# A change to a kernel

A Trainium2 kernel in Tile. Each change is traced through the code before it is run; then its result is given, and at the end why.

## The inputs

From the reference program:

~~~python
D_MODEL = 1024
BATCH = 1
SEQ = 256
DEPTH = 2
N_A_LAYERS = DEPTH // 2
N_B_LAYERS = DEPTH - N_A_LAYERS
HEAD_DIM = 64
A_HEADS = D_MODEL // (2 * HEAD_DIM)
A_VDIM = 2 * HEAD_DIM
A_QK_WIDTH = A_HEADS * 2 * HEAD_DIM
A_V_WIDTH = A_HEADS * A_VDIM
B_HEADS = D_MODEL // HEAD_DIM
B_WIDTH = B_HEADS * HEAD_DIM
FFN_HIDDEN = 256 * ((8 * D_MODEL // 3 + 255) // 256)
BLOCK_Q = 128
NUM_BUCKETS = 32
MAX_DISTANCE = 128
N_MOD = 9
EPS = 1e-6
DEPTH_2 = 1
N_MEM = 256
SC_WIDTH = D_MODEL
SC_KERNEL = 3
CF_WIDTH = D_MODEL
CF_KERNEL = 31
XA_HEADS = 4
XA_HEAD_DIM = D_MODEL // XA_HEADS
PEER_HEADS = 8
PEER_NKEYS = 128
PEER_TOPK = 16
PEER_QDIM = 256
PEER_HALF = PEER_QDIM // 2
PEER_EXPERTS = PEER_NKEYS * PEER_NKEYS
PEER_CHUNK = 128
IN_COLS = 3 * SC_WIDTH + 2 * CF_WIDTH + 2 * D_MODEL
_drawn_inputs = setup_inputs
def setup_inputs(seed=0):
    out = dict(first_inputs(seed))
    for name, value in second_inputs(seed + 1).items():
        if name != "x":
            out[name + "_2"] = value
    return out
def setup_inputs(seed=0):
    import zlib
    import numpy as np
    out = dict(_drawn_inputs(seed))
    spreads = {}
    factors = {'norm_g': 3.036,
     'a_lambda': 4.542,
     'a_subln_g': 3.97,
     'kv_ada_b': 3.365,
     'kv_norm_g': 4.913,
     'cf_b_pw1_2': 4.069,
     'cf_conv_b_2': 2.688,
     'cf_ln_g_2': 3.91,
     'cf_ln_b_2': 4.441,
     'cf_b_pw2_2': 3.095,
     'norm_xa_g_2': 8.0,
     'norm_mem_g_2': 7.204,
     'final_norm_g_2': 8.036,
     'norm_peer_g_2': 8.0,
     'peer_u_2': 2.673}
    for name, (base, spread) in spreads.items():
        noise = np.random.default_rng([zlib.crc32(name.encode()), seed]).standard_normal(out[name].shape)
        drawn = base * np.exp(spread * noise) if base else spread * noise
        out[name] = __import__('jax').numpy.asarray(drawn.astype(out[name].dtype))
    for name, factor in factors.items():
        out[name] = (out[name] * factor).astype(out[name].dtype)
    return out
~~~

## The kernel

This version passes the check below. Parts that the changes do not touch are left out, as marked.

~~~python
import math
from contextlib import ExitStack, nullcontext
import numpy as np
import concourse.bass as bass
import concourse.tile as tile
from concourse import mybir
from concourse._compat import with_exitstack
F32 = mybir.dt.float32
F32R = mybir.dt.float32r
BF16 = mybir.dt.bfloat16
U32 = mybir.dt.uint32
AF = mybir.ActivationFunctionType
ALU = mybir.AluOpType
PSUM = bass.MemoryType.PSUM
D = 1024
T = 256
KT = 8
FH = 2816
FKT = FH // 128
EPS = 1e-6
BIG = 1e30
NEG = -3.0e38
NB = 32
LAM0 = 0.8 - 0.6 * math.exp(-0.3 * 0)
VEC = {}
_n = 0
for _name, _cnt in (
    ("norm_g", 48), ("ada_b", 144), ("kv_ada_b", 16), ("kv_norm_g", 8), ("final_g", 8),
    ("norm_mix_g_2", 8), ("cf_b_pw1_2", 16), ("sc_conv_w_2", 24), ("cf_conv_w_2", 248),
    ("cf_conv_b_2", 8), ("cf_ln_g_2", 8), ("cf_ln_b_2", 8), ("cf_b_pw2_2", 8),
    ("norm_xa_g_2", 8), ("norm_mem_g_2", 8), ("norm_peer_g_2", 8), ("a_subln_g", 1),
):
    VEC[_name] = (_n, _cnt)
    _n += _cnt
NVEC = _n
def t5_bucket(rel):
    n = np.maximum(rel, 0)
    me = NB // 2
    nf = np.maximum(n, 1).astype(np.float32)
    large = me + (np.log(nf / me) / math.log(128 / me) * (NB - me)).astype(np.int32)
    return np.where(n < me, n, np.minimum(large, NB - 1))
@with_exitstack
def forward(ctx: ExitStack, tc: tile.TileContext, io, out, tap=None):
    nc = tc.nc
    pe, act, dve, pool, sync = nc.tensor, nc.scalar, nc.vector, nc.gpsimd, nc.sync
    const = ctx.enter_context(tc.tile_pool(name="const", bufs=1))
    xp = ctx.enter_context(tc.tile_pool(name="xp", bufs=1))
    hp = ctx.enter_context(tc.tile_pool(name="hp", bufs=1))
    ps = ctx.enter_context(tc.tile_pool(name="ps", bufs=4, space=PSUM))
    wkp = [None]
    BANKS = {"mm": 3, "lg": 2, "pt": 1, "po": 2}
    def bank(tag, shape):
        return ps.tile(shape, F32, tag=tag, name=tag, bufs=BANKS[tag])
    def mm_bank(shape):
        return bank("mm", shape)
    def work(tag, shape, dt=F32, bufs=2, pool_=None):
        return (pool_ or wkp[0]).tile(shape, dt, tag=tag, name=tag, bufs=bufs)
    cst = const.tile([128, 4, 128], F32, name="cst")
    vec = const.tile([128, NVEC], F32, name="vec")
    xT = xp.tile([128, KT, T], F32, name="xT")
    ones = const.tile([128, 128], F32, name="ones")
    eps_c = const.tile([128, 1], F32, name="eps_c")
    dve.memset(ones, 1.0)
    dve.memset(eps_c, EPS)
    ident, flip, tri, iota = (cst[:, i, :] for i in range(4))
    def v(name, i=0, n=1):
        c = VEC[name][0] + i
        return vec[:, c:c + n]
    class Weights:
        def __init__(self, pool_, raw_bufs, bufs):
            self.p, self.rb, self.b = pool_, raw_bufs, bufs
            self.raw = None
        def pieces(self, src, n=2048):
            raw = self.p.tile([128, 2048], F32, tag="raw", name="raw", bufs=self.rb)
            sync.dma_start(out=raw[:, :n], in_=src)
            o = 0
            while o < n:
                m = min(1024, n - o)
                yield self.split(raw[:, o:o + m], m)
                o += m
        def split(self, r, m):
            hi = self.p.tile([128, 1024], F32R, tag="whi", name="whi", bufs=self.b)
            lo = self.p.tile([128, 1024], F32R, tag="wlo", name="wlo", bufs=self.b)
            act.activation(hi[:, :m], r, AF.Copy)
            dve.tensor_tensor(lo[:, :m], r, hi[:, :m], op=ALU.subtract)
            return hi, lo
    background = []
    rate = [1.0, 0.0]
    def step(n=1):
        for _ in range(n):
            while background:
                try:
                    next(background[0])
                    break
                except StopIteration:
                    background.pop(0)
    def tick():
        rate[1] += rate[0]
        while rate[1] >= 1.0:
            rate[1] -= 1.0
            step()
    def mm3(o, a, b, start, stop):
        pe.matmul(o, a[0], b[0], start=start, stop=False)
        pe.matmul(o, a[0], b[1], start=False, stop=False)
        pe.matmul(o, a[1], b[0], start=False, stop=stop)
    def sl(pair, *idx):
        return pair[0][idx], pair[1][idx]
    def blk(piece, k, n=128):
        return piece[0][:, k * n:(k + 1) * n], piece[1][:, k * n:(k + 1) * n]
    def split_into(pair_hi, pair_lo, src, func=AF.Copy, **kw):
        act.activation(pair_hi, src, func, **kw)
        dve.tensor_tensor(pair_lo, src, pair_hi, op=ALU.subtract)
    class Stat:
        def __init__(self):
            self.ps = bank("po", [128, 2, 128])
            self.acc = None
            self.k = 0
        def add(self, ap):
            sq = work("sq", [128, T], bufs=3)
            act.activation(sq, ap, AF.Square)
            self.k += 1
            if self.k == KT:
                for t in range(2):
                    ts = slice(t * 128, t * 128 + 128)
                    pe.matmul(self.ps[:, t, :], self.acc[:, ts], ones, start=True, stop=False)
                    pe.matmul(self.ps[:, t, :], sq[:, ts], ones, start=False, stop=True)
            elif self.acc is None:
                self.acc = sq
            else:
                acc = work("sqa", [128, T], bufs=2)
                pool.tensor_tensor(acc, self.acc, sq, op=ALU.add)
                self.acc = acc
        def rstd(self):
            r = work("rstd", [128, 2], bufs=2)
            act.activation(r, self.ps[:, :, 0], AF.Sqrt, scale=1.0 / D, bias=eps_c)
            dve.reciprocal(r, r)
            return r
    def along_row(r):
        o = bank("pt", [128, T])
        for t in range(2):
            pe.matmul(o[:, t * 128:(t + 1) * 128], r[:, t:t + 1].to_broadcast([128, 128]), ident,
                      start=True, stop=True)
        return o
    def normed(src, r, a, b=None, pool_=None, tag="h"):
        p_ = pool_ or hp
        r = along_row(r)
        hi = p_.tile([128, KT, T], F32R, tag=tag + "hi", name="hi")
        lo = p_.tile([128, KT, T], F32R, tag=tag + "lo", name="lo")
        for k in range(KT):
            t = work("nt", [128, T], bufs=3)
            dve.scalar_tensor_tensor(t, src[:, k, :], a[:, k:k + 1], r, op0=ALU.mult, op1=ALU.mult)
            if b is None:
                split_into(hi[:, k, :], lo[:, k, :], t)
            else:
                act.activation(hi[:, k, :], t, AF.Identity, bias=b[:, k:k + 1])
                dve.scalar_tensor_tensor(lo[:, k, :], t, b[:, k:k + 1], hi[:, k, :],
                                         op0=ALU.add, op1=ALU.subtract)
        return hi, lo
    def fm_pair(p0, p1, h):
        o = [mm_bank([128, T]), mm_bank([128, T])]
        for k in range(KT):
            for oo, pp in zip(o, (p0, p1)):
                mm3(oo, blk(pp, k), sl(h, slice(None), k), k == 0, k == KT - 1)
        return o
    def fm_one(p, h):
        o = mm_bank([128, T])
        for k in range(KT):
            mm3(o, blk(p, k), sl(h, slice(None), k), k == 0, k == KT - 1)
        return o
    def proj_fm(W, name, h, consume, c0=0, c1=None, first=False):
        src = io[name]
        for c in range(c0, src.shape[0] if c1 is None else c1):
            it = W.pieces(src[c])
            if first and c == c0:
                for i, o in enumerate(fm_pair(next(it), next(it), h)):
                    consume(2 * c + i, o)
                tick()
                continue
            for i, p in enumerate(it):
                consume(2 * c + i, fm_one(p, h))
            tick()
    def proj_tm(W, src, h, dst):
        o = [mm_bank([128, T]), mm_bank([128, T])]
        it = W.pieces(src)
        for half in range(2):
            p = next(it)
            for kk in range(4):
                k = half * 4 + kk
                for t in range(2):
                    mm3(o[t], sl(h, slice(None), k, slice(t * 128, t * 128 + 128)),
                        blk(p, kk, 256), k == 0, k == KT - 1)
        for t in range(2):
            act.activation(dst[:, t, :], o[t], AF.Copy)
        tick()
    wsk = ExitStack()
    wp = wsk.enter_context(tc.tile_pool(name="wp", bufs=1))
    wkp[0] = wsk.enter_context(tc.tile_pool(name="wk", bufs=1))
    W = Weights(wp, 3, 4)
    xkv = wsk.enter_context(tc.tile_pool(name="xkv", bufs=1))
    xa_k = xkv.tile([128, KT, T], F32, name="xa_k")
    xa_v = xkv.tile([128, 2, D], F32, name="xa_v")
    first = ExitStack()
    adap = first.enter_context(tc.tile_pool(name="adap", bufs=1))
    msk = ExitStack()
    memp = msk.enter_context(tc.tile_pool(name="memp", bufs=1))
    memT = memp.tile([128, KT, T], F32, name="memT")
    sync.dma_start(out=memT, in_=io["memT"])
    sync.dma_start(out=vec, in_=io["vec"])
    sync.dma_start(out=cst, in_=io["cst"])
    cb = adap.tile([128, D], F32, name="cb")
    sync.dma_start(out=cb, in_=bass.AP(tensor=io["c"].tensor, offset=io["c"].offset, ap=[[0, 128], [1, D]]))
    act.activation(cb, cb, AF.Silu)
    mods = {}
    gate = [None]
    def after_gate():
        return tc.issue_after(gate[0].ins) if gate[0] is not None else nullcontext()
    def ada_part(src, chunk0, bias, name):
        acc = const.tile([128, KT], F32, name=f"acc_{name}")
        for c in range(4):
            raw = adap.tile([128, 2, D], F32, tag="araw", name="araw", bufs=2)
            sync.dma_start(out=raw, in_=src[chunk0 + c])
            for i in range(2):
                junk = adap.tile([128, D], BF16, tag="junk", name="junk", bufs=1)
                with after_gate():
                  dve.tensor_tensor_reduce(
                    out=junk, in0=raw[:, i, :], in1=cb, scale=1.0, scalar=0.0,
                    op0=ALU.mult, op1=ALU.add, accum_out=acc[:, 2 * c + i:2 * c + i + 1])
            if c < 3:
                yield
        m = const.tile([128, KT], F32, name=f"mod_{name}")
        dve.tensor_tensor(m, acc, bias, op=ALU.add)
        kind = name[-3:-1]
        if kind == "sc":
            g = v("kv_norm_g", 0, 8) if name[0] == "k" else v(
                "norm_g", (int(name[0]) * 3 + int(name[-1]) - 1) * 8, 8)
            dve.scalar_tensor_tensor(m, m, 1.0, g, op0=ALU.add, op1=ALU.mult)
        elif kind == "gt" and name[-1] != "2":
            dve.tensor_scalar(m, m, 0.5, None, op0=ALU.mult)
        mods[name] = m
        yield
    def ada_all():
        parts = [f"{k}{n}" for n in (1, 2, 3) for k in ("sh", "sc", "gt")]
        for layer in range(2):
            if layer == 1:
                for i, nm in enumerate(("k_sh1", "k_sc1")):
                    yield from ada_part(io["kv_ada"], 4 * i, v("kv_ada_b", 8 * i, 8), nm)
            for i, nm in enumerate(parts):
                yield from ada_part(io[f"ada{layer}"], 4 * i, v("ada_b", 72 * layer + 8 * i, 8),
                                    f"{layer}_{nm}")
    ada = ada_all()
    background.append(ada)
    def mod(name):
        while name not in mods:
            next(ada)
        return mods[name]
    st = Stat()
    for k in range(KT):
        st.add(memT[:, k, :])
    hm = normed(memT, st.rstd(), v("norm_mem_g_2", 0, 8))
    msk.close()
    sync.dma_start(out=xT, in_=io["xT"])
    def xa_k_evac(n, o):
        act.activation(xa_k[:, n, :], o, AF.Copy)
    proj_fm(W, "w_xk", hm, xa_k_evac, first=True)
    for c in range(4):
        proj_tm(W, io["w_xv"][c], hm, xa_v[:, :, c * 256:(c + 1) * 256])
    rate[0] = 0.73
    st = Stat()
    for k in range(KT):
        st.add(xT[:, k, :])
    last = [None]
    def residual(n, o, s, st):
        last[0] = dve.scalar_tensor_tensor(xT[:, n, :], o, s, xT[:, n, :], op0=ALU.mult, op1=ALU.add)
        st.add(xT[:, n, :])
    def ffn(f, h, gate):
        with tc.tile_pool(name="ff", bufs=1) as fp:
            ghi = fp.tile([128, FKT, T], F32R, name="ghi")
            glo = fp.tile([128, FKT, T], F32R, name="glo")
            src = io[f"ffn_in{f}"]
            for j in range(FKT):
                it = W.pieces(src[j])
                if j == 0:
                    og, ou = fm_pair(next(it), next(it), h)
                else:
                    og = fm_one(next(it), h)
                    ou = fm_one(next(it), h)
                sg = work("sil", [128, T], bufs=2)
                act.activation(sg, og, AF.Silu)
                pr = work("pr", [128, T], bufs=2)
                dve.tensor_tensor(pr, sg, ou, op=ALU.mult)
                split_into(ghi[:, j, :], glo[:, j, :], pr)
                tick()
            s = mod(gate)
            st = Stat()
            src = io[f"ffn_out{f}"]
            def stream():
                for c in range(src.shape[0]):
                    for p in W.pieces(src[c]):
                        for k in range(8):
                            yield blk(p, k)
                    tick()
            wb = stream()
            for n in range(KT):
                o = mm_bank([128, T])
                for k in range(FKT):
                    mm3(o, next(wb), (ghi[:, k, :], glo[:, k, :]), k == 0, k == FKT - 1)
                residual(n, o, s[:, n:n + 1], st)
        return st
    h = normed(xT, st.rstd(), mod("0_sc1"), mod("0_sh1"))
    st = ffn(0, h, "0_gt1")
    if tap:
        tap("x_ffn0", xT)
    rate[0] = 0.0
    with tc.tile_pool(name="aa", bufs=1) as ap_:
        h = normed(xT, st.rstd(), mod("0_sc2"), mod("0_sh2"))
        V = ap_.tile([128, 2, D], F32, name="V")
        TB = ap_.tile([128, 8, 256], F32, name="TB")
        oh = ap_.tile([32, 384], F32, tag="w", name="oh", bufs=2)
        rb = ap_.tile([32, 8], F32, name="rb")
        sync.dma_start(out=oh, in_=io["t5"])
        sync.dma_start(out=rb, in_=io["rel_bias"])
        mrow = ap_.tile([8, 384], F32, tag="wT", name="mrow", bufs=2)
        pool.memset(mrow[:, 0:256], 0.0)
        pool.memset(mrow[:, 256:384], BIG)
        pf = bank("lg", [8, 384])
        pe.matmul(pf, rb, oh, start=True, stop=True)
        gneg = ap_.tile([8, 384], F32, tag="w", name="gneg", bufs=2)
        dve.scalar_tensor_tensor(gneg, pf, -1.0, mrow, op0=ALU.mult, op1=ALU.add)
        TF = ap_.tile([128, 8, 256], F32, tag="ohi", name="TF")
        for hd in range(8):
            s_ = gneg[hd:hd + 1, :]
            sync.dma_start(out=TF[:, hd, :],
                           in_=bass.AP(tensor=s_.tensor, offset=s_.offset,
                                       ap=[list(s_.ap[0]), [1, 128], [1, 256]]))
        for q in range(4):
            pb = bank("lg", [128, 2, 256])
            pe.matmul(pb, flip, TF[:, 2 * q:2 * q + 2, :], start=True, stop=True)
            act.activation(TB[:, 2 * q:2 * q + 2, :], pb, AF.Copy)
        lamb = ap_.tile([128, 4, 64], F32, name="lamb")
        la = io["a_lambda"]
        sync.dma_start(out=lamb, in_=bass.AP(tensor=la.tensor, offset=la.offset, ap=[[0, 128], [64, 4], [1, 64]]))
        lj = ap_.tile([128, 64], F32, name="lj")
        ls = ap_.tile([128, 2], F32, name="ls")
        for i in range(2):
            dve.tensor_tensor_reduce(out=lj, in0=lamb[:, 2 * i, :], in1=lamb[:, 2 * i + 1, :], scale=1.0,
                                     scalar=0.0, op0=ALU.mult, op1=ALU.add, accum_out=ls[:, i:i + 1])
        le = ap_.tile([128, 2], F32, name="le")
        act.activation(le, ls, AF.Exp)
        nlam = ap_.tile([128, 1], F32, name="nlam")
        dve.tensor_tensor(nlam, le[:, 1:2], le[:, 0:1], op=ALU.subtract)
        dve.tensor_scalar(nlam, nlam, -LAM0, None, op0=ALU.add)
        g08 = ap_.tile([128, 1], F32, name="g08")
        dve.tensor_scalar(g08, v("a_subln_g"), 1.0 - LAM0, None, op0=ALU.mult)
        ohi = ap_.tile([128, 8, 256], F32R, tag="ohi", name="ohi")
        olo = ap_.tile([128, 8, 256], F32R, name="olo")
        qk = {}
        qz = [ap_.tile([128, 2, 256], F32, name=f"qz{i}") for i in range(4)]
# ... lines 358 to 360 left out
        def a_q(n, o):
            t = qz[n % 4]
            for m in range(2):
                rows = slice(m * 64, m * 64 + 64)
                act.activation(t[rows, m, :], o[rows, :], AF.Copy, scale=-0.125)
            qk["q", n] = t
        def a_k(n, o):
            t = ap_.tile([128, 256], F32, tag="kT", name="kT", bufs=4)
            act.activation(t, o, AF.Copy)
            qk["k", n] = t
        def a_head(hd, ss):
            qT, kT = qk.pop(("q", hd)), qk.pop(("k", hd))
            e = ap_.tile([128, 2, 384], F32, tag="e", name="e", bufs=2)
            nmx = ap_.tile([128, 4], F32, tag="nmx", name="nmx", bufs=2)
            s = ap_.tile([128, 4], F32, tag="sm", name="sm", bufs=2)
# ... lines 376 to 386 left out
            rs = ap_.tile([128, 4], F32, tag="rs", name="rs", bufs=2)
            dve.reciprocal(rs, s)
            dve.tensor_scalar(rs[:, 2:4], rs[:, 2:4], nlam, None, op0=ALU.mult)
            w = ap_.tile([128, 384], F32, tag="w", name="w", bufs=2)
# ... lines 391 to 397 left out
            wT = ap_.tile([128, 384], F32, tag="wT", name="wT", bufs=2)
# ... lines 399 to 404 left out
            o = ap_.tile([128, 2, 128], F32, tag="on", name="on", bufs=4)
# ... lines 406 to 410 left out
        def a_out(hd, o, rr):
            for t in range(2):
                c = (hd % 2) * 2 + t
                dve.tensor_scalar(o[:, t, :], o[:, t, :], rr[:, c:c + 1], None, op0=ALU.mult)
            pt = bank("po", [128, 256])
            for t in range(2):
                pe.transpose(pt[:, t * 128:(t + 1) * 128], o[:, t, :], ident)
            act.activation(ohi[:, hd, :], pt, AF.Copy, scale=g08)
            dve.scalar_tensor_tensor(olo[:, hd, :], pt, g08, ohi[:, hd, :], op0=ALU.mult, op1=ALU.subtract)
        def a_v(c):
            proj_tm(W, io["a_v"][c], h, V[:, :, c * 256:(c + 1) * 256])
        late = []
        for g in range(4):
# ... lines 424 to 429 left out
            ss = ap_.tile([128, 4], F32, tag="ss", name="ss", bufs=2)
# ... lines 431 to 435 left out
            rr = ap_.tile([128, 4], F32, tag="rr", name="rr", bufs=2)
# ... lines 437 to 442 left out
        st = Stat()
# ... lines 444 to 448 left out
    gate[0] = last[0]
    st = ffn(1, h, "0_gt3")
# ... lines 451 to 454 left out
    bp = bsk.enter_context(tc.tile_pool(name="bp", bufs=1))
    kA = bp.tile([128, 16, T], F32, name="kA")
    vB = bp.tile([128, 2, D], F32, name="vB")
    FN = bp.tile([16, T], F32, name="FN")
# ... lines 459 to 461 left out
    with tc.tile_pool(name="kvp", bufs=1) as kp:
        hk = normed(xT, r, mod("k_sc1"), mod("k_sh1"), pool_=kp, tag="k")
        fg = kp.tile([128, KT, 16], F32, name="fg")
        fgh = kp.tile([128, KT, 16], F32R, name="fgh")
        fgl = kp.tile([128, KT, 16], F32R, name="fgl")
        fb = kp.tile([16, 1], F32, name="fb")
# ... lines 468 to 470 left out
        def k_evac(n, o):
            for i in range(2):
                act.activation(kA[0:64, 2 * n + i, :], o[64 * i:64 * i + 64, :], AF.Copy)
# ... lines 474 to 477 left out
        zb = kp.tile([16, T], F32, name="zb")
        dve.tensor_scalar(zb, z, fb, None, op0=ALU.add)
        az = kp.tile([16, T], F32, name="az")
        act.activation(az, zb, AF.Abs)
        act.activation(az, az, AF.Exp, scale=-1.0)
        act.activation(az, az, AF.Ln, bias=1.0)
        dve.scalar_tensor_tensor(zb, zb, 0.0, az, op0=ALU.min, op1=ALU.subtract)
        lft = kp.tile([128, 2, 16], F32, name="lft")
# ... lines 486 to 493 left out
        FT = kp.tile([16, T], F32, name="FT")
# ... lines 495 to 502 left out
    gate[0] = kv_last[0]
    st = ffn(2, h, "1_gt1")
# ... lines 505 to 508 left out
    with tc.tile_pool(name="ba", bufs=1) as ap_:
        h = normed(xT, st.rstd(), mod("1_sc2"), mod("1_sh2"))
        ohi = ap_.tile([128, KT, 256], F32R, name="bohi")
        olo = ap_.tile([128, KT, 256], F32R, name="bolo")
        mask = ap_.tile([128, 256], F32, name="mask")
# ... lines 514 to 516 left out
        qA = ap_.tile([128, 16, T], F32, name="qA")
# ... lines 518 to 520 left out
        def b_q(n, o):
            for i in range(2):
                act.activation(qA[0:64, 2 * n + i, :], o[64 * i:64 * i + 64, :], AF.Copy, scale=-0.125)
        def b_pair(n):
            po = bank("po", [128, 2, 2, 128])
            o = ap_.tile([128, 2, 128], F32, tag="on", name="on", bufs=2)
            cols = slice(n * 128, n * 128 + 128)
            for i in range(2):
                hd = 2 * n + i
                lg = bank("lg", [128, 384])
                pe.matmul(lg[:, 0:128], qA[:, hd, 0:128], kA[:, hd, 0:128], start=True, stop=True)
                pe.matmul(lg[:, 128:384], qA[:, hd, 128:256], kA[:, hd, :], start=True, stop=True)
                e = ap_.tile([128, 384], F32, tag="e", name="e", bufs=3)
                nmx = ap_.tile([128, 2], F32, tag="nmx", name="nmx", bufs=3)
                s_ = ap_.tile([128, 2], F32, tag="sm", name="sm", bufs=3)
                for t, (a, b) in enumerate(((0, 128), (128, 384))):
                    dve.tensor_tensor_reduce(
                        out=e[:, a:b], in0=lg[:, a:b], in1=mask[:, 128 - a if t == 0 else 0:256], scale=1.0, scalar=BIG,
                        op0=ALU.add, op1=ALU.min, accum_out=nmx[:, t:t + 1])
                    act.activation(e[:, a:b], e[:, a:b], AF.Exp, scale=-1.0, bias=nmx[:, t:t + 1],
                                   accum_out=s_[:, t:t + 1])
                dve.reciprocal(s_, s_)
                pt = bank("pt", [128, 384])
                for j in range(3):
                    pe.transpose(pt[:, j * 128:(j + 1) * 128], e[:, j * 128:(j + 1) * 128], ident)
                wT = ap_.tile([128, 384], F32, tag="wT", name="wT", bufs=2)
                act.activation(wT, pt, AF.Copy)
                pe.matmul(po[:, i, 0, :], wT[:, 0:128], vB[:, 0, cols], start=True, stop=True)
                pe.matmul(po[:, i, 1, :], wT[:, 128:256], vB[:, 0, cols], start=True, stop=False)
                pe.matmul(po[:, i, 1, :], wT[:, 256:384], vB[:, 1, cols], start=False, stop=True)
                d = slice(i * 64, i * 64 + 64)
                for t in range(2):
                    dve.tensor_scalar(o[:, t, d], po[:, i, t, d], s_[:, t:t + 1], None, op0=ALU.mult)
            pt = bank("po", [128, 256])
            for t in range(2):
                pe.transpose(pt[:, t * 128:(t + 1) * 128], o[:, t, :], ident)
            act.activation(ohi[:, n, :], pt, AF.Copy)
            dve.tensor_tensor(olo[:, n, :], pt, ohi[:, n, :], op=ALU.subtract)
        for g in range(4):
            proj_fm(W, "b_w_q", h, b_q, g, g + 1, first=(g == 0))
            b_pair(2 * g)
            b_pair(2 * g + 1)
        s = mod("1_gt2")
        st = Stat()
        proj_fm(W, "b_w_o", (ohi, olo), lambda n, o: residual(n, o, s[:, n:n + 1], st))
    bsk.close()
    if tap:
        tap("x_attn1", xT)
    h = normed(xT, st.rstd(), mod("1_sc3"), mod("1_sh3"))
    rate[0] = 0.5
    gate[0] = last[0]
    st = ffn(3, h, "1_gt3")
    rate[0] = 1.0
    first.close()
    background.clear()
    r = along_row(st.rstd())
    st = Stat()
    for k in range(KT):
        dve.scalar_tensor_tensor(xT[:, k, :], xT[:, k, :], v("final_g", k), r, op0=ALU.mult, op1=ALU.mult)
        st.add(xT[:, k, :])
    if tap:
        tap("x_first", xT)
    def residual2(n, o, st):
        dve.tensor_tensor(xT[:, n, :], o, xT[:, n, :], op=ALU.add)
        st.add(xT[:, n, :])
    h = normed(xT, st.rstd(), v("norm_mix_g_2", 0, 8))
    with tc.tile_pool(name="cv", bufs=1) as cp:
        cf = cp.tile([128, KT, 288], F32, name="cf")
        cfc = cp.tile([128, KT, T], F32, name="cfc")
        scx = cp.tile([128, KT, 258], F32, name="scx")
        gsc = cp.tile([128, KT, T], F32, name="gsc")
        gcf = cp.tile([128, KT, T], F32, name="gcf")
# ... lines 593 to 595 left out
        def conv_cf():
            for i in range(KT):
                while i >= ready[0]:
                    yield
                dve.tensor_scalar(cfc[:, i, :], cf[:, i, 0:T], v("cf_conv_w_2", i * 31), v("cf_conv_b_2", i),
                                  op0=ALU.mult, op1=ALU.add)
                for j in range(1, 31):
                    dve.scalar_tensor_tensor(cfc[:, i, :], cf[:, i, j:j + T], v("cf_conv_w_2", i * 31 + j),
                                             cfc[:, i, :], op0=ALU.mult, op1=ALU.add)
                    yield
        held = {}
        def cf_evac(n, o):
            i = n // 2
            if n % 2 == 0:
                held["a"] = o
                return
            sg = work("sil", [128, T], bufs=2)
            act.activation(sg, o, AF.Sigmoid, bias=v("cf_b_pw1_2", 8 + i))
            dve.scalar_tensor_tensor(cf[:, i, 30:30 + T], held["a"], v("cf_b_pw1_2", i), sg,
                                     op0=ALU.add, op1=ALU.mult)
            ready[0] = i + 1
            step(4)
        def scx_evac(n, o):
            i = n // 2
            if n % 2 == 0:
                t = work("pr", [128, T], bufs=2)
                act.activation(t, o, AF.Copy)
                held["c"] = t
                return
            dve.tensor_tensor(scx[:, i, 2:2 + T], held["c"], o, op=ALU.mult)
            step(6)
        yhi = cp.tile([128, KT, T], F32R, tag="phi", name="yhi", bufs=2)
        ylo = cp.tile([128, KT, T], F32R, tag="plo", name="ylo", bufs=2)
        def scb_evac(i, o):
            t = cp.tile([128, T], F32, tag="sct", name="sct", bufs=2)
            dve.tensor_scalar(t, scx[:, i, 0:T], v("sc_conv_w_2", i * 3), None, op0=ALU.mult)
            for j in (1, 2):
                dve.scalar_tensor_tensor(t, scx[:, i, j:j + T], v("sc_conv_w_2", i * 3 + j), t,
                                         op0=ALU.mult, op1=ALU.add)
            dve.tensor_tensor(t, t, o, op=ALU.mult)
            split_into(yhi[:, i, :], ylo[:, i, :], t)
            step(4)
        def gate_evac(n, o):
            act.activation((gsc if n < 8 else gcf)[:, n % 8, :], o, AF.Sigmoid)
            step(4)
        conv = conv_cf()
        background.append(conv)
        proj_fm(W, "w_cf", h, cf_evac, first=True)
        proj_fm(W, "w_scx", h, scx_evac)
        proj_fm(W, "w_scb", h, scb_evac)
        proj_fm(W, "w_gate", h, gate_evac)
        def sc_out(n, o):
            dve.tensor_tensor(gsc[:, n, :], gsc[:, n, :], o, op=ALU.mult)
            step(4)
        proj_fm(W, "sc_w_out", (yhi, ylo), sc_out)
        for _ in conv:
            pass
        background.clear()
        pm = bank("po", [128, T])
        for i in range(KT):
            pe.matmul(pm, ones, cfc[:, i, :], start=(i == 0), stop=(i == KT - 1))
        mu = cp.tile([128, T], F32, name="mu")
        act.activation(mu, pm, AF.Copy, scale=1.0 / D)
        st = Stat()
        for i in range(KT):
            dve.tensor_tensor(cfc[:, i, :], cfc[:, i, :], mu, op=ALU.subtract)
            st.add(cfc[:, i, :])
        r = along_row(st.rstd())
        chi = cp.tile([128, KT, T], F32R, tag="phi", name="chi", bufs=2)
        clo = cp.tile([128, KT, T], F32R, tag="plo", name="clo", bufs=2)
        for i in range(KT):
            t = work("nt", [128, T], bufs=3)
            dve.tensor_tensor(t, cfc[:, i, :], r, op=ALU.mult)
            act.activation(cfc[:, i, :], t, AF.Silu, scale=v("cf_ln_g_2", i), bias=v("cf_ln_b_2", i))
            split_into(chi[:, i, :], clo[:, i, :], cfc[:, i, :])
        mhi = cp.tile([128, KT, T], F32R, tag="phi", name="mhi", bufs=2)
        mlo = cp.tile([128, KT, T], F32R, tag="plo", name="mlo", bufs=2)
        def pw2(n, o):
            dve.scalar_tensor_tensor(gcf[:, n, :], o, v("cf_b_pw2_2", n), gcf[:, n, :], op0=ALU.add, op1=ALU.mult)
            dve.tensor_tensor(gcf[:, n, :], gcf[:, n, :], gsc[:, n, :], op=ALU.add)
            split_into(mhi[:, n, :], mlo[:, n, :], gcf[:, n, :])
        proj_fm(W, "cf_w_pw2", (chi, clo), pw2, first=True)
        st = Stat()
        proj_fm(W, "w_mix_out", (mhi, mlo), lambda n, o: residual2(n, o, st), first=True)
    if tap:
        tap("x_conv", xT)
    h = normed(xT, st.rstd(), v("norm_xa_g_2", 0, 8))
    with tc.tile_pool(name="xa", bufs=1) as ap_:
        ohi = ap_.tile([128, KT, 256], F32R, name="xohi")
        olo = ap_.tile([128, KT, 256], F32R, name="xolo")
        qs = {}
        def x_q(n, o):
            t = ap_.tile([128, 256], F32, tag="qT", name="qT", bufs=4)
            act.activation(t, o, AF.Copy, scale=1.0 / 16)
            qs[n] = t
        def x_head(hd):
            lg = bank("lg", [128, 2, T])
            for t in range(2):
                for d in range(2):
                    pe.matmul(lg[:, t, :], qs[2 * hd + d][:, t * 128:(t + 1) * 128], xa_k[:, 2 * hd + d, :],
                              start=(d == 0), stop=(d == 1))
            nmx = ap_.tile([128, 2], F32, tag="nmx", name="nmx", bufs=2)
            dve.tensor_reduce(nmx, lg, axis=mybir.AxisListType.X, op=ALU.max, negate=True)
            e = ap_.tile([128, 2, T], F32, tag="e", name="e", bufs=2)
            s_ = ap_.tile([128, 2], F32, tag="sm", name="sm", bufs=2)
            for t in range(2):
                act.activation(e[:, t, :], lg[:, t, :], AF.Exp, bias=nmx[:, t:t + 1], accum_out=s_[:, t:t + 1])
            dve.reciprocal(s_, s_)
            for t in range(2):
                dve.tensor_scalar(e[:, t, :], e[:, t, :], s_[:, t:t + 1], None, op0=ALU.mult)
            pt = bank("pt", [128, 2, T])
            for m in range(2):
                for t in range(2):
                    pe.transpose(pt[:, m, t * 128:(t + 1) * 128], e[:, t, m * 128:(m + 1) * 128], ident)
            wT = ap_.tile([128, 2, T], F32, tag="wT", name="wT", bufs=2)
# ... lines 711 to 721 left out
        st = Stat()
# ... lines 723 to 727 left out
    NI = 128
    MID = 64
    with tc.tile_pool(name="pw", bufs=1) as pw, tc.tile_pool(name="pe0", bufs=1) as p0:
        W = Weights(pw, 2, 3)
        S0 = p0.tile([128, MID, T], F32, name="S0")
        sel3 = p0.tile([128, 3, T], F32, name="sel3")
        def experts_u(e0, e1, evac):
            for c in range(e0 // 2, e1 // 2):
                for i, p in enumerate(W.pieces(io["peer_u"][c])):
                    evac(2 * c + i, fm_one(p, h))
        with tc.tile_pool(name="tk", bufs=1) as tk:
            sk = tk.tile([128, 2, 128], F32, name="sk")
            sync.dma_start(out=sk, in_=io["subkeys"])
            SC = tk.tile([128, 2, 16, 128], F32, name="SC")
            tops = tk.tile([128, 2, 16, 16], F32, name="tops")
            topi = tk.tile([128, 2, 16, 16], U32, name="topi")
            todo = []
            def q_evac(n, o):
                q = tk.tile([128, T], F32, tag="pq", name="pq", bufs=2)
                act.activation(q, o, AF.Copy)
                pss = bank("lg", [128, 2, 128])
                for t in range(2):
                    pe.matmul(pss[:, t, :], q[:, t * 128:(t + 1) * 128], sk[:, n % 2, :], start=True, stop=True)
                act.activation(SC[:, :, n, :], pss, AF.Copy)
                todo.append(n)
                step(4)
            def top16(src, val, idx):
                dve.max(out=val[:, 0:8], in_=src)
                dve.max_index(out=idx[:, 0:8], in_max=val[:, 0:8], in_values=src)
                dve.match_replace(out=src, in_to_replace=val[:, 0:8], in_values=src, imm_value=NEG)
                dve.max(out=val[:, 8:16], in_=src)
                dve.max_index(out=idx[:, 8:16], in_max=val[:, 8:16], in_values=src)
            def topk():
# ... lines 761 to 767 left out
                for t in range(2):
                    tv = tops[:, t].rearrange("p (h w) k -> p h w k", w=2)
                    ca = tk.tile([128, 8, 112], F32, tag="ca", name="ca", bufs=1)
# ... lines 771 to 777 left out
                    fs = tk.tile([128, 8, 16], F32, tag="fs", name="fs", bufs=1)
                    fi = tk.tile([128, 8, 16], U32, tag="fi", name="fi", bufs=1)
# ... lines 780 to 782 left out
                    topf = tk.tile([128, 16, 16], F32, tag="topf", name="topf", bufs=1)
                    dve.tensor_copy(topf, topi[:, t])
                    bits = tk.tile([128, 4, 8, 16], U32, tag="bits", name="bits", bufs=1)
# ... lines 786 to 788 left out
                    ab = tk.tile([128, 2, 8, 16], F32, tag="ab", name="ab", bufs=1)
# ... lines 790 to 794 left out
                    res = tk.tile([128, 3, 128], F32, tag="res", name="res", bufs=1)
                    tf = topf.rearrange("p (h w) k -> p h w k", w=2)
                    for which in range(2):
                        eq = tk.tile([128, 8, 16, 16], F32, tag="eq", name="eq", bufs=1)
# ... lines 799 to 809 left out
                    gs = tk.tile([128, 8], F32, tag="gs", name="gs", bufs=1)
# ... lines 811 to 822 left out
            def evac0(i, o):
                act.activation(S0[:, i, :], o, AF.Gelu)
                step(2)
# ... lines 826 to 831 left out
        with tc.tile_pool(name="pe1", bufs=1) as p1:
            wkp[0] = p1
            S1 = p1.tile([128, NI - MID, T], F32, name="S1")
            def group(g, m):
                pg = bank("lg", [128, 4, 128])
                for j in range(4):
                    t = 4 * g + j
                    A = p1.tile([128, 128], F32, tag="va", name="ohA", bufs=4)
                    B = p1.tile([128, 128], F32, tag="vb", name="ohB", bufs=4)
# ... lines 841 to 857 left out
            def evac1(i, o):
                tau = 4 * done[0]
                k = i - MID
                if tau < T:
                    act.activation(S1[:, k, tau:], o[:, tau:], AF.Gelu)
                if tau > 0:
                    t = work("sil", [128, T], bufs=1)
                    act.activation(t[:, :tau], o[:, :tau], AF.Gelu)
                    dve.tensor_tensor(S1[:, k, :tau], S1[:, k, :tau], t[:, :tau], op=ALU.mult)
                if done[0] < 64:
                    group(done[0], i + 1)
                    done[0] += 1
# ... lines 870 to 874 left out
            for c in range(NI // 2):
                for i, p in enumerate(W.pieces(io["peer_v"][c])):
                    e = 2 * c + i
                    a = S0[:, e, :] if e < MID else S1[:, e - MID, :]
                    for t in range(2):
                        ph = p1.tile([128, 128], F32R, tag="va", name="vph", bufs=4)
                        pl = p1.tile([128, 128], F32R, tag="vb", name="vpl", bufs=4)
# ... lines 882 to 886 left out
            fin = W.p.tile([128, 2048], F32, tag="raw", name="fin", bufs=2)[:, :D]
            fg_ = io["final_norm_g_2"]
            sync.dma_start(out=fin, in_=bass.AP(tensor=fg_.tensor, offset=fg_.offset, ap=[[0, 128], [1, D]]))
            ss = p1.tile([128, 2], F32, name="fss")
            for t in range(2):
                y = W.p.tile([128, D], F32, tag=("whi", "wlo")[t], name="y", bufs=3)
# ... lines 893 to 898 left out
                jk = W.p.tile([128, 2048], F32, tag="raw", name="jk", bufs=2)
# ... lines 900 to 904 left out
def _cols(a):
    a = np.asarray(a)
    return np.ascontiguousarray(a.reshape(-1, 128).T)
def _fm(w):
    n = w.shape[1]
    a = w.reshape(8, 128, n // 256, 2, 128).transpose(2, 1, 3, 0, 4)
    return np.ascontiguousarray(a).reshape(n // 256, 128, 2048)
def _tm(w):
    n = w.shape[1]
    a = w.reshape(8, 128, n // 256, 256).transpose(2, 1, 0, 3)
    return np.ascontiguousarray(a).reshape(n // 256, 128, 2048)
def _pairs(a, b):
    k, n = a.shape
    w = np.stack([a.reshape(k, n // 128, 128), b.reshape(k, n // 128, 128)], axis=2)
    return w.reshape(k, 2 * n)
def _ffn_out(w):
    a = w.reshape(FKT, 128, 8, 128).transpose(2, 0, 1, 3).reshape(8 * FKT // 16, 16, 128, 128)
    return np.ascontiguousarray(a.transpose(0, 2, 1, 3)).reshape(8 * FKT // 16, 128, 2048)
def _ada(w):
    n = w.shape[1]
    return np.ascontiguousarray(w.reshape(D, n // 256, 2, 128).transpose(1, 3, 2, 0))
# ... lines 926 to 978 left out
def program(arrays):
    import concourse.bacc as bacc
    nc = bacc.Bacc("TRN2", target_bir_lowering=False, num_devices=1)
    io = {n: nc.dram_tensor(n, a.shape, mybir.dt.from_np(a.dtype), kind="ExternalInput").ap()
          for n, a in arrays.items()}
    out = nc.dram_tensor("out", (T, D), F32, kind="ExternalOutput").ap()
    with tile.TileContext(nc) as tc:
        forward(tc, io, out)
    return nc
def kernel(**inputs):
    from concourse.bass_utils import run_bass_kernel_spmd
    arrays = layout(inputs)
    nc = program(arrays)
    r = run_bass_kernel_spmd(nc, [arrays], core_ids=[0])
    return r.results[0]["out"].reshape(1, T, D)
~~~

## The check

Each version is built for the chip and then run in the instruction-level simulator with its race detector on. The run must end, and the outputs must be finite and agree with the reference within bounds. A version can fail by a data race, a semaphore race, a deadlock, NaN or inf, wrong values, a read of memory that it has not written, or a refusal by the build. The simulator fills memory that was never written with NaN and refuses most reads of bytes that still belong to an earlier tile. Tile gives a tile its slot at its first write; tiles of one tag take their slots in the order in which the code first writes them, while other ready work may be reordered; a deadlock over slots is found when the kernel is built. The race detector takes semaphore waits and drains, with what follows from them, as order. Queue order serves between TensorE's matmuls and transposes, except in the row-tile case below; on another engine it does not order a compute instruction's write after an earlier compute instruction's read, whatever the distance. It also counts as data races, when nothing orders them, two engines on one PSUM bank and 32-partition quadrant, reads included; two matmuls from different row tiles of one tiling mode into one bank and quadrant; and two Pool instructions in which different Q7 cores both read or both write the same 16 partitions, the cores being counted from each operand's start partition. A wait on an engine's compute instruction covers its earlier compute instructions. Most reads of SBUF or PSUM bytes last written under another tensor's name are refused, padding included.

## Change 1, to the kernel above

~~~diff
--- before.py
+++ after.py
@@ -70,13 +70,13 @@
         def __init__(self, pool_, raw_bufs, bufs):
             self.p, self.rb, self.b = pool_, raw_bufs, bufs
             self.raw = None
-        def pieces(self, src, n=2048):
+        def pieces(self, src, n=2048, whole=()):
             raw = self.p.tile([128, 2048], F32, tag="raw", name="raw", bufs=self.rb)
             sync.dma_start(out=raw[:, :n], in_=src)
             o = 0
             while o < n:
                 m = min(1024, n - o)
-                yield self.split(raw[:, o:o + m], m)
+                yield (raw[:, o:o + m],) if o // 1024 in whole else self.split(raw[:, o:o + m], m)
                 o += m
         def split(self, r, m):
             hi = self.p.tile([128, 1024], F32R, tag="whi", name="whi", bufs=self.b)
@@ -111,15 +111,21 @@
         act.activation(pair_hi, src, func, **kw)
         dve.tensor_tensor(pair_lo, src, pair_hi, op=ALU.subtract)
     class Stat:
-        def __init__(self):
+        def __init__(self, on_pe=False):
             self.ps = bank("po", [128, 2, 128])
             self.acc = None
             self.k = 0
-        def add(self, ap):
+            self.on_pe = on_pe
+            if on_pe:
+                self.ps2 = bank("lg", [128, 2, 128])
+        def add(self, ap, scale=1.0):
             sq = work("sq", [128, T], bufs=3)
-            act.activation(sq, ap, AF.Square)
+            act.activation(sq, ap, AF.Square, scale=scale)
             self.k += 1
-            if self.k == KT:
+            if self.on_pe:
+                pe.matmul(self.ps[:, 0, :], sq[:, 0:128], ones, start=(self.k == 1), stop=(self.k == KT))
+                pe.matmul(self.ps2[:, 0, :], sq[:, 128:256], ones, start=(self.k == 1), stop=(self.k == KT))
+            elif self.k == KT:
                 for t in range(2):
                     ts = slice(t * 128, t * 128 + 128)
                     pe.matmul(self.ps[:, t, :], self.acc[:, ts], ones, start=True, stop=False)
@@ -127,12 +133,23 @@
             elif self.acc is None:
                 self.acc = sq
             else:
-                acc = work("sqa", [128, T], bufs=2)
+                acc = work("sqa", [128, T], bufs=3)
                 pool.tensor_tensor(acc, self.acc, sq, op=ALU.add)
                 self.acc = acc
         def rstd(self):
-            r = work("rstd", [128, 2], bufs=2)
-            act.activation(r, self.ps[:, :, 0], AF.Sqrt, scale=1.0 / D, bias=eps_c)
+            r = work("rstd", [128, 2], bufs=3)
+            if self.on_pe:
+                act.activation(r[:, 0:1], self.ps[:, 0, 0:1], AF.Sqrt, scale=1.0 / D, bias=eps_c)
+                act.activation(r[:, 1:2], self.ps2[:, 0, 0:1], AF.Sqrt, scale=1.0 / D, bias=eps_c)
+            else:
+                act.activation(r, self.ps[:, :, 0], AF.Sqrt, scale=1.0 / D, bias=eps_c)
+            dve.reciprocal(r, r)
+            return r
+        def rstd_after(self, r1):
+            r = work("rstd", [128, 2], bufs=3)
+            dve.tensor_tensor(r, r1, r1, op=ALU.mult)
+            dve.tensor_tensor(r, self.ps[:, :, 0], r, op=ALU.mult)
+            act.activation(r, r, AF.Sqrt, scale=1.0 / D, bias=eps_c)
             dve.reciprocal(r, r)
             return r
     def along_row(r):
@@ -141,13 +158,13 @@
             pe.matmul(o[:, t * 128:(t + 1) * 128], r[:, t:t + 1].to_broadcast([128, 128]), ident,
                       start=True, stop=True)
         return o
-    def normed(src, r, a, b=None, pool_=None, tag="h"):
+    def normed(src, r, a, b=None, pool_=None, tag="h", keep=None):
         p_ = pool_ or hp
         r = along_row(r)
         hi = p_.tile([128, KT, T], F32R, tag=tag + "hi", name="hi")
         lo = p_.tile([128, KT, T], F32R, tag=tag + "lo", name="lo")
         for k in range(KT):
-            t = work("nt", [128, T], bufs=3)
+            t = work("nt", [128, T], bufs=3) if keep is None else keep[:, k, :]
             dve.scalar_tensor_tensor(t, src[:, k, :], a[:, k:k + 1], r, op0=ALU.mult, op1=ALU.mult)
             if b is None:
                 split_into(hi[:, k, :], lo[:, k, :], t)
@@ -162,24 +179,27 @@
             for oo, pp in zip(o, (p0, p1)):
                 mm3(oo, blk(pp, k), sl(h, slice(None), k), k == 0, k == KT - 1)
         return o
-    def fm_one(p, h):
+    def fm_one(p, h, h32=None):
         o = mm_bank([128, T])
         for k in range(KT):
+            if len(p) == 1:
+                pe.matmul(o, p[0][:, k * 128:(k + 1) * 128], h32[:, k, :], start=(k == 0), stop=(k == KT - 1))
+                continue
             mm3(o, blk(p, k), sl(h, slice(None), k), k == 0, k == KT - 1)
         return o
-    def proj_fm(W, name, h, consume, c0=0, c1=None, first=False):
+    def proj_fm(W, name, h, consume, c0=0, c1=None, first=False, whole=(), h32=None):
         src = io[name]
         for c in range(c0, src.shape[0] if c1 is None else c1):
-            it = W.pieces(src[c])
+            it = W.pieces(src[c], whole=whole if not (first and c == c0) else ())
             if first and c == c0:
                 for i, o in enumerate(fm_pair(next(it), next(it), h)):
                     consume(2 * c + i, o)
                 tick()
                 continue
             for i, p in enumerate(it):
-                consume(2 * c + i, fm_one(p, h))
+                consume(2 * c + i, fm_one(p, h, h32))
             tick()
-    def proj_tm(W, src, h, dst):
+    def proj_tm(W, src, h, dst, scale=None):
         o = [mm_bank([128, T]), mm_bank([128, T])]
         it = W.pieces(src)
         for half in range(2):
@@ -190,7 +210,7 @@
                     mm3(o[t], sl(h, slice(None), k, slice(t * 128, t * 128 + 128)),
                         blk(p, kk, 256), k == 0, k == KT - 1)
         for t in range(2):
-            act.activation(dst[:, t, :], o[t], AF.Copy)
+            act.activation(dst[:, t, :], o[t], AF.Copy, scale=1.0 if scale is None else scale[:, t:t + 1])
         tick()
     wsk = ExitStack()
     wp = wsk.enter_context(tc.tile_pool(name="wp", bufs=1))
@@ -204,8 +224,10 @@
     msk = ExitStack()
     memp = msk.enter_context(tc.tile_pool(name="memp", bufs=1))
     memT = memp.tile([128, KT, T], F32, name="memT")
-    sync.dma_start(out=memT, in_=io["memT"])
-    sync.dma_start(out=vec, in_=io["vec"])
+    for k in (0, 4):
+        sync.dma_start(out=memT[:, k:k + 4, :], in_=io["memT"][:, k:k + 4, :])
+        if k == 0:
+            sync.dma_start(out=vec, in_=io["vec"])
     sync.dma_start(out=cst, in_=io["cst"])
     cb = adap.tile([128, D], F32, name="cb")
     sync.dma_start(out=cb, in_=bass.AP(tensor=io["c"].tensor, offset=io["c"].offset, ap=[[0, 128], [1, D]]))
@@ -253,17 +275,25 @@
         while name not in mods:
             next(ada)
         return mods[name]
+    gm_ = v("norm_mem_g_2", 0, 8)
+    hm = (hp.tile([128, KT, T], F32R, tag="hhi", name="hi"), hp.tile([128, KT, T], F32R, tag="hlo", name="lo"))
+    for k in range(KT):
+        act.activation(hm[0][:, k, :], memT[:, k, :], AF.Copy, scale=gm_[:, k:k + 1])
+        dve.scalar_tensor_tensor(hm[1][:, k, :], memT[:, k, :], gm_[:, k:k + 1], hm[0][:, k, :],
+                                 op0=ALU.mult, op1=ALU.subtract)
     st = Stat()
     for k in range(KT):
         st.add(memT[:, k, :])
-    hm = normed(memT, st.rstd(), v("norm_mem_g_2", 0, 8))
+    rm = st.rstd()
+    rm_row = memp.tile([128, T], F32, name="rm_row")
+    act.activation(rm_row, along_row(rm), AF.Copy)
+    def xa_k_evac(n, o):
+        dve.tensor_tensor(xa_k[:, n, :], o, rm_row, op=ALU.mult)
+    proj_fm(W, "w_xk", hm, xa_k_evac, first=True)
+    sync.dma_start(out=xT, in_=io["xT"])
+    for c in range(4):
+        proj_tm(W, io["w_xv"][c], hm, xa_v[:, :, c * 256:(c + 1) * 256], scale=rm)
     msk.close()
-    sync.dma_start(out=xT, in_=io["xT"])
-    def xa_k_evac(n, o):
-        act.activation(xa_k[:, n, :], o, AF.Copy)
-    proj_fm(W, "w_xk", hm, xa_k_evac, first=True)
-    for c in range(4):
-        proj_tm(W, io["w_xv"][c], hm, xa_v[:, :, c * 256:(c + 1) * 256])
     rate[0] = 0.73
     st = Stat()
     for k in range(KT):
@@ -272,7 +302,7 @@
     def residual(n, o, s, st):
         last[0] = dve.scalar_tensor_tensor(xT[:, n, :], o, s, xT[:, n, :], op0=ALU.mult, op1=ALU.add)
         st.add(xT[:, n, :])
-    def ffn(f, h, gate):
+    def ffn(f, h, gate, more=None):
         with tc.tile_pool(name="ff", bufs=1) as fp:
             ghi = fp.tile([128, FKT, T], F32R, name="ghi")
             glo = fp.tile([128, FKT, T], F32R, name="glo")
@@ -305,6 +335,8 @@
                 for k in range(FKT):
                     mm3(o, next(wb), (ghi[:, k, :], glo[:, k, :]), k == 0, k == FKT - 1)
                 residual(n, o, s[:, n:n + 1], st)
+                if more is not None:
+                    more.add(xT[:, n, :], scale=v("final_g", n))
         return st
     h = normed(xT, st.rstd(), mod("0_sc1"), mod("0_sh1"))
     st = ffn(0, h, "0_gt1")
@@ -569,22 +601,22 @@
     h = normed(xT, st.rstd(), mod("1_sc3"), mod("1_sh3"))
     rate[0] = 0.5
     gate[0] = last[0]
-    st = ffn(3, h, "1_gt3")
+    st2 = Stat()
+    st = ffn(3, h, "1_gt3", more=st2)
     rate[0] = 1.0
     first.close()
     background.clear()
-    r = along_row(st.rstd())
-    st = Stat()
-    for k in range(KT):
-        dve.scalar_tensor_tensor(xT[:, k, :], xT[:, k, :], v("final_g", k), r, op0=ALU.mult, op1=ALU.mult)
-        st.add(xT[:, k, :])
-    if tap:
-        tap("x_first", xT)
+    r1 = st.rstd()
+    r12 = st2.rstd_after(r1)
+    dve.tensor_tensor(r12, r12, r1, op=ALU.mult)
+    gfm = const.tile([128, KT], F32, name="gfm")
+    dve.tensor_tensor(gfm, v("final_g", 0, 8), v("norm_mix_g_2", 0, 8), op=ALU.mult)
     def residual2(n, o, st):
         dve.tensor_tensor(xT[:, n, :], o, xT[:, n, :], op=ALU.add)
         st.add(xT[:, n, :])
-    h = normed(xT, st.rstd(), v("norm_mix_g_2", 0, 8))
     with tc.tile_pool(name="cv", bufs=1) as cp:
+        h32 = cp.tile([128, KT, T], F32, name="h32")
+        h = normed(xT, r12, gfm, keep=h32)
         cf = cp.tile([128, KT, 288], F32, name="cf")
         cfc = cp.tile([128, KT, T], F32, name="cfc")
         scx = cp.tile([128, KT, 258], F32, name="scx")
@@ -641,9 +673,14 @@
         conv = conv_cf()
         background.append(conv)
         proj_fm(W, "w_cf", h, cf_evac, first=True)
-        proj_fm(W, "w_scx", h, scx_evac)
-        proj_fm(W, "w_scb", h, scb_evac)
-        proj_fm(W, "w_gate", h, gate_evac)
+        row = along_row(r1)
+        for k in range(KT):
+            dve.scalar_tensor_tensor(xT[:, k, :], xT[:, k, :], v("final_g", k), row, op0=ALU.mult, op1=ALU.mult)
+        if tap:
+            tap("x_first", xT)
+        proj_fm(W, "w_scx", h, scx_evac, whole=(1,), h32=h32)
+        proj_fm(W, "w_scb", h, scb_evac, whole=(1,), h32=h32)
+        proj_fm(W, "w_gate", h, gate_evac, whole=(1,), h32=h32)
         def sc_out(n, o):
             dve.tensor_tensor(gsc[:, n, :], gsc[:, n, :], o, op=ALU.mult)
             step(4)
@@ -656,7 +693,7 @@
             pe.matmul(pm, ones, cfc[:, i, :], start=(i == 0), stop=(i == KT - 1))
         mu = cp.tile([128, T], F32, name="mu")
         act.activation(mu, pm, AF.Copy, scale=1.0 / D)
-        st = Stat()
+        st = Stat(on_pe=True)
         for i in range(KT):
             dve.tensor_tensor(cfc[:, i, :], cfc[:, i, :], mu, op=ALU.subtract)
             st.add(cfc[:, i, :])
~~~

### Trace

**Step 1. Inventory, in the diff's order.**
- `pieces` gains `whole`: a listed 1024-column piece is yielded as a one-tuple of raw F32, with no `whi`/`wlo`.
- `Stat` gains `on_pe` (a second bank `ps2`, tag `lg`), a `scale` on the Square, `sqa` bufs 2→3 and `rstd` bufs 2→3; `rstd_after` is new.
- - `normed` gains `keep`; `fm_one` gains `h32`, `proj_fm` gains `h32` and `whole`; `proj_tm` gains `scale`.
- The memT load is split in two, with `vec` between the halves.
- `hm` is built unnormalised; `rm_row` [128,256] is new in `memp`; `msk.close()` and the xT load move later.
- `ffn` gains `more`; ffn(3) feeds `st2`; `gfm` is new in const; `h32` is new in `cv`.
- The final_g scaling of xT moves behind `w_cf`; three projections get `whole=(1,)`; the conv norm uses `on_pe`.

**Step 2. Is the startup hm legal and correctly scaled?** Both memT halves, k=0..3 and 4..7, cover all 8 blocks. `vec` is loaded before `gm_` is read in code order, and Tile waits on the DMA. `act.activation(hm[0]..., AF.Copy, scale=gm_[:, k:k+1])` has a [128,1] scale, a form that the Trainium skill's ScalarE page allows. The low part is `memT*g - hi`, so hi+lo = memT·g. For w_xk the output is [feature, token], so the factor must run along columns. `along_row` gives sum over k of r[k]·ident[k,n] = r[n] on every partition, and `rm_row` copies it. For w_xv the output is [token, feature], so `scale[:, t:t+1]` per partition is the right axis. Both equal the old values up to rounding. The layout of `io["memT"]` lies in left-out lines; the old whole-tile DMA is consistent with a sliceable [128,8,256].

**Step 3. Do later allocations meet the open `memp`?** While `memp` is open, `ada_part` takes `araw` and `junk` from `adap` and `mod_*` from const. The FFN already does that with `ff` open above them. `rm_row` is last read by the evacuation of w_xk's last block, before `msk.close()` in code. The close is LIFO: `memp` was entered after `adap`. Tags `hhi`/`hlo` match those `normed` forms from `tag="h"`, and the next `normed` waits for hm's last matmul.

**Step 4. Two Stats in ffn(3): do slots deadlock?** `po` has two banks. First writes are at n=7: `st.ps`, then `st2.ps`; the attention's `po` tiles are already read out, so two slots serve two tiles.
The `sq` slots (3): n=0 gives sq0 (st.acc) and sq1 (st2.acc). At n=1, st takes sq2 and Pool writes sqa0 = sq0+sq2. Then st2's sq3 waits for sq0's slot, which that Pool add frees; the add needs only earlier Squares. So sqa1 = sq1+sq3.
The `sqa` slots (3): at n=2, st writes sqa2 and frees sqa0; st2's sqa3 takes that slot and frees sqa1. At n=6 each Stat again ends with one held, and at n=7 PE reads both. Two buffers would have stuck at n=2; three do not. The reuse of a slot that Pool itself read is a tile release, on which Tile makes the new writer wait.

**Step 5. Is the folded norm the same number?** `more.add(..., scale=v("final_g", n))` squares g·x, with n the feature block, after `residual` wrote that block. `rstd_after` forms r1²·Σ(gx)², then 1/sqrt(mean+eps). This is the rstd of x·g·r1. Then r12·r1 times `gfm` = final_g·norm_mix_g gives the old h. `dve.tensor_tensor(r, self.ps[:, :, 0], r, ...)` has one PSUM input, which the Trainium skill's PSUM page permits; its columns t=0,1 were both written. `r1` occupies one of three `rstd` slots until `along_row(r1)`, `r12` another until `normed`'s `along_row`.

**Step 6. Does the late xT scaling read stale or rescaled data?** `normed(xT, r12, gfm, keep=h32)` reads the unscaled xT; the loop after w_cf scales it once; `residual2` first reads xT at w_mix_out. `row` takes the sole `pt` bank after normed's row is consumed. Nothing between reads xT, so the order is sound.

**Step 7. The whole pieces.** For c=0, o=0 the piece is split; at o=1024, `1024//1024 = 1` is in `whole`, so `fm_one` sees length 1 and runs 8 F32 matmuls, lhsT p[0][:, k·128:+128], rhs `h32[:, k, :]`, start at 0, stop at 7. All h32 blocks were written by normed's loop. The three calls leave `first` False. raw slots are freed by PE reads instead of by splits; the fourth load waits on matmuls already ahead of it. No cycle appears.

**Step 8. `on_pe`.** Can two open groups clear each other? `ps[:, 0, :]` is in a `po` bank and `ps2[:, 0, :]` in an `lg` bank, so each start clears only its own bank, which the Trainium skill's PSUM page names as the zero region. Starts fall at k==1, stops at 8. `pm` holds the other `po` bank, and the convolution section uses no other `lg` tile. The unwritten [:,1,:] halves are never read: `rstd` reads column 0 of index 0 in each and fills r's two columns.

**Step 9. Space.** At ffn(2), in bytes per partition: wp 57344; wk 9216 (sq, sqa, nt) + 4096 + 96 = 13408; xkv 16384; hp 16384; xp 8192; const 2048+2336+512+32+1280+32 = 6240; adap 4096+16384+2048 = 22528; ff 45056; bp 16384+8192+1024 = 25600. The total is 211136 against about 212,800, a margin of about 1,700. The growth here is 1088. At `cv`, adap is gone: 117952 + 77888 + 8192 (h32) = 204032. Printed tiles fit; a left-out tile in the earlier section could narrow the former.

**Step 10. Forecast.** No printed line yields a race, unwritten read or wrong factor. The riskiest access is the interleaved `sqa` allocation, closed by `bufs=3`; next is the ffn(2) space total, closed by step 9's sum unless an unseen tile is large. The version is expected to pass.

Verdict before the run: it passes the check (chance of passing: 86 in 100).

### Result

The version passed the check.

## Why change 1 passed

A near version deadlocked:

~~~text
DeadlockException: Deadlock detected!
Tile sqa_12711 (needed by I-12712, InstTensorTensor from kernel.py::137) is waiting for a slot of tag 'sqa' (without tag= or offset=, a tile's tag is its name) of pool 'wk' (bufs=2); all of that tag's slots are held by sqa_12619, sqa_12623.
Tile sq_12799 (needed by I-12800, InstActivation from kernel.py::123) is waiting for a slot of tag 'sq' (without tag= or offset=, a tile's tag is its name) of pool 'wk' (bufs=3); all of that tag's slots are held by sq_12709, sq_12713, sq_12795.
[cut]
~~~

From that version to this one:

~~~diff
--- before.py
+++ after.py
@@ -134,5 +134,5 @@
                 self.acc = sq
             else:
-                acc = work("sqa", [128, T], bufs=2)
+                acc = work("sqa", [128, T], bufs=3)
                 pool.tensor_tensor(acc, self.acc, sq, op=ALU.add)
                 self.acc = acc
~~~

The place likeliest to break is ffn(3), where `residual` feeds `st` and `more.add(...)` feeds `st2` for the same block. Each `Stat` keeps one `sqa` tile as its running sum. `add` writes the new sum while reading the old one, so two Stats need three slots: two held, one being written. The line `acc = work("sqa", [128, T], bufs=3)` supplies the third.

With two slots, n=1 leaves `sqa_12619` and `sqa_12623` held, which fits one sum for each Stat. At n=2 the add for `st` needs `sqa_12711`. Its slot would come only from releasing an old sum: one is an input of that same add, the other of the next Stat's add, which is later in the tag's order. The message names exactly these holders and `bufs=2`.

The `sq` line follows from it: `sq_12709` and `sq_12713` are likely the n=2 squares whose adds cannot run, `sq_12795` the first n=3 square, and `sq_12799` finds no slot. In the passing version the n=2 add takes the free slot, releases its old sum, and the second Stat takes that one; the pattern repeats to n=6. At n=7 TensorE reads both sums. The deciding rule, that a slot frees only after its tile's last access (here a read), is shown by the message with the code.

On a chip. No chip run of this version is shown, and a pass in the simulator leaves that open.

The trace in hindsight. The forecast was right. Step 4 decided it: "Two buffers would have stuck at n=2; three do not" is what the near version's message shows for two and this version's pass for three, and its slot walk recounts. Step 9 also recounts: 211136 at ffn(2) against about 212,800 leaves about 1,700, and `cv` gives 77888 before `h32`, 204032 with it. The run settles the doubts about left-out tiles in step 9 and the unseen layout of `io["memT"]` in step 2, both of which rested on left-out lines. It also bears out, in the simulator, the two accumulation groups in separate banks in step 8. The trace named no second fault.

To carry over. When a change runs two accumulators of one class at the same time, count the slots of the running-sum tag as one held tile for each plus one for the sum being written, and walk the first three trips.
